# A change to a kernel

A Trainium2 kernel in raw Bass. Each change is traced through the code before it is run; then its result is given, and at the end why.

## The inputs

From the reference program:

~~~python
D_MODEL = 1024
BATCH = 1
SEQ = 1024
DEPTH = 2
CTX_LEN = 256
GRID_W = 64
INNER = D_MODEL
HEAD_DIM = 64
A_WIDTH = INNER // 2
B_WIDTH = INNER - A_WIDTH
B_HEADS = B_WIDTH // HEAD_DIM
B_KV_HEADS = B_HEADS // 4
KV_WIDTH = B_KV_HEADS * HEAD_DIM
CONV_WIDTH = 31
Q_BLOCK = 128
ROPE_THETA = 10000.0
C_WIDTH = INNER // 2
C_GROUPS = 4
C_GROUP_DIM = C_WIDTH // C_GROUPS
D_WIDTH = INNER - C_WIDTH
D_HEADS = D_WIDTH // HEAD_DIM
NA_ROWS = 8
NA_COLS = 16
EPS = 1e-6
NEG_INF = -1e30
N_AB = (DEPTH + 1) // 2
N_CD = DEPTH // 2
AB_Q_OFF = 2 * A_WIDTH
AB_K_OFF = AB_Q_OFF + B_WIDTH
AB_V_OFF = AB_K_OFF + KV_WIDTH
AB_Z_OFF = AB_V_OFF + KV_WIDTH
AB_IN = AB_Z_OFF + INNER
CD_Q_OFF = C_WIDTH
CD_K_OFF = CD_Q_OFF + D_WIDTH
CD_V_OFF = CD_K_OFF + D_WIDTH
CD_Z_OFF = CD_V_OFF + D_WIDTH
CD_IN = CD_Z_OFF + INNER
N_Q_HEADS = 8
N_KV_HEADS = 2
GQA_GROUP = N_Q_HEADS // N_KV_HEADS
WINDOW = 128
ATT_BLOCK = 128
ROPE_BASE = 10000.0
Q_DIM = N_Q_HEADS * HEAD_DIM
SG_GROUPS = 8
def setup_inputs(seed=0):
    out = dict(first_inputs(seed))
    for name, value in second_inputs(seed + 1).items():
        if name != "x":
            out[name + "_2"] = value
    return out
def setup_inputs(seed=0):
    import zlib
    import numpy as np
    out = dict(_drawn_inputs(seed))
    spreads = {}
    factors = {'ctx': 2.861,
     'ab_b_ada': 6.345,
     'ab_norm_g': 4.344,
     'ab_conv_b': 8.0,
     'ab_ln_g': 5.725,
     'ab_ln_b': 8.0,
     'ab_q_norm_g': 8.0,
     'ab_k_norm_g': 8.0,
     'cd_b_ada': 6.418,
     'cd_norm_g': 4.1,
     'cd_rpb': 8.0,
     'ctx_2': 8.21,
     'attn_sink_2': 8.0,
     'b_router_group_2': 18.726,
     'b_router_expert_2': 17.352}
    for name, (base, spread) in spreads.items():
        noise = np.random.default_rng([zlib.crc32(name.encode()), seed]).standard_normal(out[name].shape)
        drawn = base * np.exp(spread * noise) if base else spread * noise
        out[name] = __import__('jax').numpy.asarray(drawn.astype(out[name].dtype))
    for name, factor in factors.items():
        out[name] = (out[name] * factor).astype(out[name].dtype)
    return out
~~~

## The kernel

This version passes the check below. Parts that the changes do not touch are left out, as marked.

~~~python
from contextlib import ExitStack
import numpy as np
import concourse.bass as bass
from concourse import mybir
F32 = mybir.dt.float32
I32 = mybir.dt.int32
ALU = mybir.AluOpType
ACT = mybir.ActivationFunctionType
X_AXIS = mybir.AxisListType.X
P = 128
D = 1024
KT = D // P
S = 1024
# ... lines 14 to 18 left out
NA_ROWS, NA_COLS = 8, 16
RPB_R, RPB_C = 2 * NA_ROWS - 1, 2 * NA_COLS - 1
EPS = 1e-6
NEG = -1e30
SCALE = HEAD ** -0.5
# ... lines 24 to 29 left out
UNIT = KT * 512
# ... lines 31 to 47 left out
def program(nc, t):
    with ExitStack() as ctx:
        def sem(name):
            return ctx.enter_context(nc.semaphore(name))
# ... lines 52 to 54 left out
        def mem(at, *dims, n=P):
            size = int(np.prod(dims))
            a = arena[0:n, at:at + size]
            if len(dims) == 2:
                return a.rearrange("p (a b) -> p a b", a=dims[0])
            if len(dims) == 3:
                return a.rearrange("p (a b c) -> p a b c", a=dims[0], b=dims[1])
            return a
        def bank(i, n=1):
            return banks[:, i * 512:(i + n) * 512]
        XT, HT, HC, YT, YC, XC, RING, KEEP = 0, 8192, 16384, 18432, 26624, 28672, 30720, 38912
        STAGE = words - 3 * UNIT
        x_l, h_l, y_l = (mem(a, KT, S) for a in (XT, HT, YT))
        x_c, h_c, y_c = (mem(a, KT, L) for a in (XC, HC, YC))
        ring = mem(RING, 2, UNIT)
# ... lines 70 to 72 left out
        NMOD = {"ab": (24, 2), "cd": (24, 2), "l0": (48, 2), "l1": (48, 2)}
# ... lines 74 to 79 left out
        SILU = at; at += 32
# ... lines 81 to 94 left out
        ident, ones, eps = c("ident"), c("ones"), c("eps")
        stage_end = sem("stage_end")
        loaded = sem("loaded")
        block = ctx.enter_context(nc.Block())
        def closer(eng):
            at_ = [0]
            def close(name):
                assert STAGES[at_[0]] == name
                at_[0] += 1
# ... lines 104 to 106 left out
        ring_in = [sem(f"ring_in{i}") for i in range(2)]
        unit_used = {}
        units = []
        def add_units(name, mat, numbers, kv=None):
            for j in numbers:
                col = 512 * j - (256 if kv is not None and j > kv else 0)
                units.append((name, j, mat, col, 256 if j == kv else 512))
        add_units("ab_ada", t["ab_w_ada"], range(6))
        add_units("ab_in", t["ab_w_in"], (0, 1, 2, 3), 3)
        add_units("cd_ada", t["cd_w_ada"], range(6))
        add_units("l0_ada", t["w_ada0"], range(12))
        add_units("l1_ada", t["w_ada1"], range(12))
        add_units("ab_in", t["ab_w_in"], (4, 5), 3)
        add_units("ab_out", t["ab_w_out"], range(2))
        add_units("cd_in", t["cd_w_in"], (0,))
        for half in range(2):
            units.append(("four", 2 * half, t["four_cos"], 512 * half, 512))
            units.append(("four", 2 * half + 1, t["four_sin"], 512 * half, 512))
        add_units("cd_in", t["cd_w_in"], range(1, 6))
        add_units("cd_out", t["cd_w_out"], range(2))
        add_units("ev_in", t["w_in_even"], range(4), 1)
        add_units("ev_out", t["w_out_even"], range(2))
        UNITS_TO_MOE0 = len(units)
        add_units("od_in", t["w_in_odd"], range(6))
        add_units("od_out", t["w_out_odd"], range(2))
        unit_no = {(n, j): i for i, (n, j, *_) in enumerate(units)}
        def unit_wait(pe, name, j):
            n = unit_no[(name, j)]
            pe.wait_ge(ring_in[n % 2], 16 * (n // 2 + 1))
            return ring[:, n % 2].rearrange("p (k n) -> p k n", k=KT)
        class Group:
            def __init__(self, unit, cols, rows, kind, dst, **more):
                self.unit, self.cols, self.rows, self.kind, self.dst = unit, cols, rows, kind, dst
                self.more = more
        proj_mm = sem("proj_mm")
        proj_ev = {"A": sem("proj_ev_act"), "D": sem("proj_ev_dve")}
        half_out = sem("half_out")
# ... lines 144 to 146 left out
        class Projection:
            def __init__(self, groups, per_unit, half=None):
                self.groups, self.half = groups, half
                self.mm0 = total["mm"]
                self.half_used, n_times = [], 0
                self.reader, self.nth = [], []
                count = {"A": total["A"], "D": total["D"]}
                for g in groups:
                    e = READER[g.kind]
                    count[e] += 1
                    self.reader.append(e)
                    self.nth.append(count[e])
                    unit_used[unit_no[g.unit]] = (proj_mm, self.mm0 + len(self.reader))
                    if g.kind in ("sigmoid", "silu", "keep"):
                        self.half_used.append(None)
                    if g.kind == "times":
                        self.half_used[n_times] = (proj_ev["D"], count["D"])
                        n_times += 1
                    if g.kind == "silu":
                        total["half"] += 1
                        self.half_used[-1] = (half_out, total["half"])
                total["mm"] += len(groups)
                total["A"], total["D"] = count["A"], count["D"]
            def pe(self, pe):
                for g, grp in enumerate(self.groups):
                    if g == 0 or self.groups[g - 1].unit != grp.unit:
                        wts = unit_wait(pe, *grp.unit)
                    if g >= 8:
                        pe.wait_ge(proj_ev[self.reader[g - 8]], self.nth[g - 8])
                    for k in range(KT):
                        if grp.rows[0] == "tok":
                            _, src, t0, n = grp.rows
                            lhsT, rhs = src[:, k, t0:t0 + P], wts[:, k, grp.cols[0]:grp.cols[1]]
                        else:
                            _, src, t0, n = grp.rows
                            lhsT, rhs = wts[:, k, grp.cols[0]:grp.cols[1]], src[:, k, t0:t0 + n]
                        last = pe.matmul(bank(g % 8)[:, 0:n], lhsT, rhs, start=k == 0, stop=k == KT - 1)
                    last.then_inc(proj_mm, 1)
            def act(self, a):
                halves = 0
                for g, grp in enumerate(self.groups):
# ... lines 188 to 190 left out
                    src = bank(g % 8)[:, 0:n]
                    a.wait_ge(proj_mm, self.mm0 + g + 1)
                    if grp.kind == "copyA":
                        a.activation(grp.dst, src, ACT.Copy).then_inc(proj_ev["A"], 1)
                    elif grp.kind == "gelu":
                        a.activation(grp.dst, src, ACT.Gelu).then_inc(proj_ev["A"], 1)
                    else:
                        if halves >= 4:
                            a.wait_ge(*self.half_used[halves - 4])
                        f = {"sigmoid": ACT.Sigmoid, "silu": ACT.Silu, "keep": ACT.Copy}[grp.kind]
                        a.activation(self.half[:, halves % 4, 0:n], src, f).then_inc(proj_ev["A"], 1)
                        halves += 1
            def dve(self, d):
                halves = 0
                for g, grp in enumerate(self.groups):
                    n = grp.rows[3]
                    src = bank(g % 8)[:, 0:n]
                    if grp.kind == "silu":
                        d.wait_ge(proj_ev["A"], self.nth[g])
                        d.tensor_tensor(grp.dst, grp.dst, self.half[:, halves % 4, 0:n],
                                        ALU.mult).then_inc(half_out, 1)
                        halves += 1
                    if self.reader[g] != "D":
                        continue
                    d.wait_ge(proj_mm, self.mm0 + g + 1)
                    if grp.kind == "copyD":
                        d.tensor_copy(grp.dst, src).then_inc(proj_ev["D"], 1)
                    elif grp.kind == "resid":
                        d.scalar_tensor_tensor(out=grp.dst, in0=src, scalar=grp.more["gate"], in1=grp.dst,
                                               op0=ALU.mult, op1=ALU.add).then_inc(proj_ev["D"], 1)
                    elif grp.kind == "times":
                        d.wait_ge(proj_ev["A"], self.nth[g - grp.more["back"]])
                        d.tensor_tensor(grp.dst, src, self.half[:, halves % 4, 0:n],
                                        ALU.mult).then_inc(proj_ev["D"], 1)
                        halves += 1
# ... lines 226 to 229 left out
        G_U = mem(STAGE, 4, S + L + 2 * (TAPS - 1))
# ... lines 231 to 246 left out
        AB_TMP = STAGE + 7920
# ... lines 248 to 252 left out
        for i, (w_, t0, n) in enumerate(chunks()):
# ... lines 254 to 309 left out
        for i, (w_, t0, n) in enumerate(chunks()):
# ... lines 311 to 324 left out
        prod = mem(STAGE, KT, S + 2)
        gate_b = mem(YT, KT, S)
        for ct in range(KT):
            base = 3 * ct * 128
            for j, kind in ((0, "keep"), (1, "times"), (2, "copyA")):
                u_, c0 = (base + 128 * j) // 512, (base + 128 * j) % 512
                for (w_, t0, n) in chunks(False):
                    dst = prod[:, ct, 1 + t0:1 + t0 + n] if kind == "times" else gate_b[:, ct, t0:t0 + n]
                    g_.append(Group(("od_in", u_), (c0, c0 + 128), ("ch", h_l, t0, n), kind, dst, back=2))
        OD_TMP = STAGE + KT * (S + 2)
        P_OD = Projection(g_, 0, half=mem(OD_TMP, 4, 512))
        P_OD_O = Projection(out_groups("od_out", "l1", 16, False), 0)
        silu_c = mem(SILU, 32)
        mod_mm = sem("mod_mm")
        MODS = [("ab", "ab_ada", "ab_b_ada", 0), ("cd", "cd_ada", "cd_b_ada", 0), ("l0", "l0_ada", "b_ada0", 1),
                ("l1", "l1_ada", "b_ada1", 1)]
        def mod_bank(which):
            a_ = 128 + 2 * sum(NMOD[m[0]][0] for m in MODS[1:which])
            return bank(7)[:, a_:a_ + 2 * NMOD[MODS[which][0]][0]]
# ... lines 344 to 351 stand in the diff
                if ct % 4 == 0:
                    wts = unit_wait(pe, wname, ct // 4)
                for k in range(KT):
                    last = pe.matmul(mod_bank(which)[:, 2 * ct:2 * ct + 2], wts[:, k, ct % 4 * 128:ct % 4 * 128 + 128],
                                     silu_c[:, 16 * blk + 2 * k:16 * blk + 2 * k + 2], start=k == 0,
                                     stop=k == KT - 1)
                if ct % 4 == 3:
                    last.then_inc(mod_mm, 1)
                yield
# ... lines 361 to 367 stand in the diff
            if n == 48:
                todo.append((name + "b", 32, {"l0": "g_norm2_0", "l1": "g_norm2_1"}[name]))
            for out, t0, g in todo:
                link(d.tensor_scalar(gs[out], mod[name][:, t0:t0 + 8], 1.0, None, ALU.add))
                link(d.tensor_tensor(gs[out], gs[out], v(g, 0, 8).unsqueeze(2).broadcast_to([P, 8, 2]), ALU.mult))
        nrm_sq, nrm_mm, nrm_rt, nrm_x, nrm_rc = (sem(s_) for s_ in ("nrm_sq", "nrm_mm", "nrm_rt", "nrm_x", "nrm_rc"))
        nrm_total = [0, 0]
        class Norm:
            def __init__(self, context, scale, shift, final=False):
                self.ch = chunks(context)
                self.scale, self.shift, self.final = scale, shift, final
                self.tiles0, self.ch0 = nrm_total
                nrm_total[0] += KT * len(self.ch)
                nrm_total[1] += len(self.ch)
                self.root = mem(words - 3 * 512, 3, 512)
            def act(self, a):
                for i, (w_, t0, n) in enumerate(self.ch):
# ... lines 385 to 400 left out
            def pe(self, pe):
                for i, (w_, t0, n) in enumerate(self.ch):
                    for k in range(KT):
                        pe.wait_ge(nrm_sq, self.tiles0 + KT * i + k + 1)
                        last = pe.matmul(bank(i)[:, 0:n], ones, h_of[w_][:, k, t0:t0 + n], start=k == 0,
                                         stop=k == KT - 1)
                    last.then_inc(nrm_mm, 1)
            def dve(self, d):
                for i, (w_, t0, n) in enumerate(self.ch):
                    d.wait_ge(nrm_rt, self.ch0 + i + 1)
                    d.reciprocal(self.root[:, i, 0:n], self.root[:, i, 0:n]).then_inc(nrm_rc, 1)
                    d.wait_ge(nrm_rc, self.ch0 + i + 1)
                    for k in range(KT):
                        d.tensor_tensor(h_of[w_][:, k, t0:t0 + n], x_of[w_][:, k, t0:t0 + n],
                                        self.root[:, i, 0:n], ALU.mult).then_inc(nrm_x, 1)
# ... lines 416 to 426 left out
        conv_n = sem("conv_n")
        ln_sq, ln_mm, ln_rt, ln_x, ln_c = (sem(s_) for s_ in ("ln_sq", "ln_mm", "ln_rt", "ln_x", "ln_c"))
        ln_root = mem(STAGE, 3, 512)
        def conv_dve(d):
            n = 0
            for tap in range(TAPS):
                for ct in range(4):
                    for w_, T in ((0, S), (1, L)):
                        out = y_of[w_][:, ct, 0:T]
                        a0 = u_at[w_] - HALF + tap
                        src = G_U[:, ct, a0:a0 + T]
                        wt = v("ab_conv_w", ct * TAPS + tap)
                        if tap == 0:
                            d.tensor_scalar(out, src, wt, v("ab_conv_b", ct), ALU.mult, ALU.add).then_inc(conv_n, 1)
                        else:
                            d.wait_ge(conv_n, n - 7)
                            d.scalar_tensor_tensor(out=out, in0=src, scalar=wt, in1=out, op0=ALU.mult,
# ... lines 444 to 449 stand in the diff
                    last = pe.matmul(bank(i)[:, 0:n], ones, y_of[w_][:, k, t0:t0 + n], start=k == 0, stop=k == 3)
                last.then_inc(ln_mm, 1)
            for i, (w_, t0, n) in enumerate(chunks()):
                for k in range(4):
                    pe.wait_ge(ln_sq, 4 * i + k + 1)
                    last = pe.matmul(bank(3 + i)[:, 0:n], ones, ln_sqr[w_][:, k, t0:t0 + n], start=k == 0,
                                     stop=k == 3)
                last.then_inc(ln_mm, 1)
        ln_sqr = (mem(STAGE + 1536, 4, S), mem(STAGE + 1536 + 4 * S, 4, L))
        def ln_dve(d):
            for i, (w_, t0, n) in enumerate(chunks()):
                d.wait_ge(ln_mm, i + 1)
                for k in range(4):
                    y = y_of[w_][:, k, t0:t0 + n]
                    d.scalar_tensor_tensor(out=y, in0=bank(i)[:, 0:n], scalar=-1.0 / 512, in1=y, op0=ALU.mult,
                                           op1=ALU.add).then_inc(ln_c, 1)
            for i, (w_, t0, n) in enumerate(chunks()):
# ... lines 467 to 470 left out
                for k in range(4):
                    y = y_of[w_][:, k, t0:t0 + n]
                    d.scalar_tensor_tensor(out=y, in0=y, scalar=v("ab_ln_g", k), in1=r, op0=ALU.mult,
                                           op1=ALU.mult).then_inc(ln_x, 1)
# ... lines 475 to 489 left out
        hd_ld, hd_sq, hd_mm, hd_rt, hd_q, hd_sw, hd_done = (
            sem(s_) for s_ in ("hd_ld", "hd_sq", "hd_mm", "hd_rt", "hd_q", "hd_sw", "hd_done"))
# ... lines 492 to 495 left out
        def pieces(i):
            a, b, _ = ab_heads[i]
# ... lines 498 to 517 left out
        def hd_dve(d, link):
            d.wait_ge(hd_ld, 16)
            for i in range(5):
                g = v(ab_heads[i][2])
                for j, (q, t0, n) in enumerate(pieces(i)):
# ... lines 523 to 526 left out
                    d.scalar_tensor_tensor(out=q, in0=q, scalar=g, in1=r, op0=ALU.mult,
                                           op1=ALU.mult).then_inc(hd_q, 1)
# ... lines 529 to 536 left out
        ev_ld, ev_sw, ev_done = sem("ev_ld"), sem("ev_sw"), sem("ev_done")
# ... lines 538 to 547 left out
        def rope_dve(d, link):
            d.wait_ge(ev_ld, 16)
            for i in range(5):
                for j in range(2):
# ... lines 552 to 554 left out
                    link(d.tensor_tensor(ev_tmp, bank(j), rope_e[:, 1, t0:t0 + 512], ALU.mult))
                    link(d.tensor_tensor(q, q, rope_e[:, 0, t0:t0 + 512], ALU.mult))
                    link(d.tensor_tensor(q, q, ev_tmp, ALU.add))
                    d.sem_inc(ev_done, 1)
        s_ready, mx_ready, p_ready = sem("s_ready"), sem("mx_ready"), sem("p_ready")
        pt_ready = sem("pt_ready")
        pt_ev = [sem("pt_ev_dve"), sem("pt_ev_act")]
        pv_done = sem("pv_done")
        o_norm = sem("o_norm")
# ... lines 564 to 570 stand in the diff
                self.s_banks = 3 if self.wide else 2
                self.turn_lag = 4 if self.wide else 3
                self.P = [mem(a_, p_words) for a_ in p_at]
                self.n_pt = n_pt
                self.PT = mem(pt_at, n_pt, 512)
                self.pe_fill, self.dve_fill = pe_fill, dve_fill
                self.O = mem(o_at, 2, 128)
                self.groups = []
                self.of_unit = []
                for i, un in enumerate(units_):
                    mine = [un["chunks"][j:j + 4] for j in range(0, len(un["chunks"]), 4)]
                    self.of_unit.append([len(self.groups) + j for j in range(len(mine))])
                    self.groups += mine
                self.tile_of = []
                n = 0
                for un in units_:
                    self.tile_of.append(n)
                    if un["full"] or un["side"] == 1:
                        n += 1
                self.u0, self.g0, self.t0 = att_total["units"], list(att_total["groups"]), att_total["tiles"]
                att_total["units"] += len(units_)
                att_total["groups"][0] += (len(self.groups) + 1) // 2
                att_total["groups"][1] += len(self.groups) // 2
                att_total["tiles"] += n
            def units_done(self, n):
                return self.u0 + n
# ... lines 597 to 612 left out
            def pe(self, pe, fill=iter(())):
                for i in range(len(self.u) + 4):
                    turn = i - self.turn_lag
                    if i < len(self.u):
                        un = self.u[i]
                        sc = self.scores(i)
                        if i >= 2:
                            pe.wait_ge(p_ready, self.units_done(i - 1))
                        if self.wide and self.ends_tile(turn):
                            self.out_turn(pe, turn, i)
                        for (r0, r1, c0, q, k) in un["scores"]:
                            if self.wide and self.ends_tile(turn) and c0 == 1024:
                                pe.wait_ge(ot_done, self.tiles_done(self.tile_of[turn] + 1))
                            last = pe.matmul(sc[r0:r1, c0:c0 + k.shape[1]], q, k, start=True, stop=True)
                        last.then_inc(s_ready, 1)
                    elif self.wide and self.ends_tile(turn):
                        self.out_turn(pe, turn, i)
                    if 2 <= i < len(self.u) + 2:
# ... lines 631 to 636 stand in the diff
                pb = self.P[i % 3]
                pe.wait_ge(p_ready, self.units_done(i + 1))
                mine = self.of_unit[i]
                def turn(g):
                    before = g - 1 if self.wide else g - 2
                    if before >= 0:
                        pe.wait_ge(pt_ev[before % 2], self.copies_done(before))
                    for j, (c0, K, V) in enumerate(self.groups[g]):
                        last = pe.transpose(self.tbank(g)[0:K, 128 * j:128 * j + 128], pb[:, c0:c0 + K], ident)
                    last.then_inc(pt_ready, 1)
                def values(g):
                    pe.wait_ge(pt_ev[g % 2], self.copies_done(g))
                    if g == mine[0] and i >= 1:
                        pe.wait_ge(o_norm, self.units_done(i))
                    for j, (c0, K, V) in enumerate(self.groups[g]):
                        last = pe.matmul(bank(7)[:, 0:V.shape[1]], self.PT[0:K, g % self.n_pt, 128 * j:128 * j + 128],
                                         V, start=g == mine[0] and j == 0,
# ... lines 654 to 667 stand in the diff
                pe.wait_ge(o_norm, self.units_done(i + 1))
                if tile >= 1:
                    pe.wait_ge(ot_done, self.tiles_done(tile))
                pe.transpose(self.turned(tile, slot), self.O[:, tile % 2], ident).then_inc(ot_ready, 1)
            def dve(self, d, link, fill=iter(())):
                if self.pad:
                    for p in self.P:
                        link(d.memset(p[:, 0:self.pad], 0.0))
                for i in range(len(self.u) + 2):
                    copies = [g for g in self.of_unit[i - 2] if g % 2 == 0] if i >= 2 else []
                    for g in copies[:1]:
                        self.copy(d, g, 0)
                    if i < len(self.u):
                        self.maximum(d, link, i)
                    for g in copies[1:]:
                        self.copy(d, g, 0)
                    for _ in range(self.dve_fill):
                        next(fill, None)
                    if i >= 2:
                        self.divide(d, link, i - 2)
                for _ in fill:
                    pass
            def maximum(self, d, link, i):
                un, sc, pb, st = self.u[i], self.scores(i), self.P[i % 3], stat[:, i % 4]
                d.wait_ge(s_ready, self.units_done(i + 1))
                if i >= 4:
                    d.wait_ge(o_norm, self.units_done(i - 3))
                if un["add"]:
# ... lines 696 to 705 left out
                    src, scale = pb[:, self.pad:self.pad + un["n"]], -1.0
                else:
                    src, scale = sc[:, 0:un["n"]], -SCALE
# ... lines 709 to 711 left out
                d.tensor_scalar(st[:, 1:2], st[:, 0:1], scale, None, ALU.mult).then_inc(mx_ready, 1)
            def divide(self, d, link, i):
                un, st = self.u[i], stat[:, i % 4]
                d.wait_ge(p_ready, self.units_done(i + 1))
# ... lines 716 to 723 left out
                d.tensor_scalar(o, bank(7)[:, 0:o.shape[1]], st[:, 4:5], None, ALU.mult).then_inc(o_norm, 1)
            def copy(self, eng, g, which):
                eng.wait_ge(pt_ready, self.groups_done(g + 1))
                if g >= self.n_pt:
                    eng.wait_ge(pv_done, self.groups_done(g - self.n_pt + 1))
# ... lines 729 to 735 left out
                last.then_inc(pt_ev[which], 1)
            def act(self, a):
                for i in range(len(self.u) + 4):
                    turn = i - self.turn_lag
# ... lines 740 to 745 left out
                    if i < len(self.u):
                        un, st = self.u[i], stat[:, i % 4]
                        pb, n = self.P[i % 3], un["n"]
                        a.wait_ge(mx_ready, self.units_done(i + 1))
                        if i >= 4:
                            a.wait_ge(o_norm, self.units_done(i - 3))
                        if un["add"]:
                            src, scale = pb[:, self.pad:self.pad + n], 1.0
                        else:
                            src, scale = self.scores(i)[:, 0:n], SCALE
# ... lines 756 to 763 left out
            def write(self, a, i, slot):
                tile = self.tile_of[i]
                a.wait_ge(ot_ready, self.tiles_done(tile + 1))
                src = self.turned(tile, slot)
                for (r0, r1, c0, c1, dst) in self.u[i]["dst"]:
                    last = a.activation(dst, src[r0:r1, c0:c1], ACT.Copy)
                last.then_inc(ot_done, 1)
        us = []
        for qb in range(10):
            w_, q0 = qb // 8, 128 * (qb % 8)
            for ct in range(4):
                for side in range(2):
                    r = slice(64 * side, 64 * side + 64)
                    q = y_of[w_][r, 4 + ct, q0:q0 + 128]
                    k0 = 0 if w_ == 0 else S
                    nk = S + L - k0
                    sc, c0 = [], 0
                    while c0 < nk:
                        n = min(512, nk - c0)
                        sc.append((0, 128, c0, q, kT[r, k0 + c0:k0 + c0 + n]))
                        c0 += n
# ... lines 785 to 792 stand in the diff
        for r_ in range(ROWS):
            rs = min(max(r_ - NA_ROWS // 2, 0), ROWS - NA_ROWS)
            for pr in range(4):
                sc = []
                for side in range(2):
                    r = slice(64 * side, 64 * side + 64)
                    q = y_l[r, 4 + pr, GRID * r_:GRID * r_ + GRID]
                    sc.append((64 * side, 64 * side + 64, 0, q, kcd[r, pr, GRID * rs:GRID * rs + 512]))
                    sc.append((64 * side, 64 * side + 64, 512, q, kcd[r, pr, S:S + L]))
# ... lines 802 to 804 left out
                else:
                    ch = [(128 * j, P, vcd[:, rs // 2 + j, cols]) for j in range(4)]
                    ch.append((512, 64, vcd[0:64, rs // 2 + 4, cols]))
# ... lines 808 to 810 left out
                us.append(dict(scores=sc, n=768, s0=0, sink=None, chunks=ch, full=True, side=0,
                               add=[(0, 512, bias[:, pr, d0:d0 + NA_ROWS].rearrange("p a b -> p (a b)")),
# ... lines 813 to 818 left out
        us = []
# ... lines 820 to 841 left out
        f_ld, f_ab, f_abe, f_t, f_te, f_y, f_ye = (sem(s_) for s_ in ("f_ld", "f_ab", "f_abe", "f_t", "f_te", "f_y", "f_ye"))
# ... lines 843 to 850 left out
        def four_pe(pe):
# ... lines 852 to 868 left out
            for half in range(2):
                wts = [unit_wait(pe, "four", 2 * half), unit_wait(pe, "four", 2 * half + 1)]
# ... lines 871 to 880 left out
        def four_dve(d, link):
# ... lines 882 to 884 left out
            d.tensor_scalar(f_m[:, 1], bank(1), -1.0, None, ALU.mult).then_inc(f_abe, 1)
# ... lines 886 to 888 left out
            for pr in range(4):
                d.wait_ge(nb_ld, 16 * (3 + 2 * pr))
                src = hank.rearrange("p (a b) -> p a b", a=RPB_R)[:, :, ::-1]
# ... lines 892 to 894 left out
        nb_ld, nb_use = sem("nb_ld"), sem("nb_use")
        def four_pool(g):
            g.dma_start(m_na, t["na_mask"]).then_inc(nb_ld, 16)
            for pr in range(4):
                if pr:
                    g.wait_ge(nb_use, pr)
                for side in range(2):
                    src = bass.AP(t["rpb_pad"].tensor, (2 * pr + side) * RPB_R * 127,
                                  [[1, GRID], [127, RPB_R], [1, GRID]])
                    g.dma_start(hank[64 * side:64 * side + 64].rearrange("p (a b) -> p a b", a=RPB_R),
                                src).then_inc(nb_ld, 16)
# ... lines 906 to 912 left out
        g_ld, g_sum, g_c, g_sq, g_z, g_b, g_mm, g_ev = (
            sem(s_) for s_ in ("g_ld", "g_sum", "g_c", "g_sq", "g_z", "g_b", "g_mm", "g_ev"))
# ... lines 915 to 934 left out
        def sgu_dve(d, link):
            for j in range(8):
                d.wait_ge(g_sum, j + 1)
                d.tensor_scalar(z_st[:, j, 1:2], z_st[:, j, 0:1], -1.0 / 512, None, ALU.mult).then_inc(g_c, 1)
            d.wait_ge(g_c, 8)
            for j in range(8):
                d.tensor_scalar(zev[:, j], zev[:, j], z_st[:, j, 1:2], None, ALU.add).then_inc(g_c, 1)
# ... lines 942 to 945 left out
            for j in range(8):
                d.scalar_tensor_tensor(out=zev[:, j], in0=zev[:, j], scalar=z_st[:, j, 0:1], in1=g_row,
                                       op0=ALU.mult, op1=ALU.mult).then_inc(g_z, 1)
# ... lines 949 to 978 left out
        def conv3_dve(d, link):
            acc = mem(OD_TMP, 2, S)
            for ct in range(KT):
                a_ = acc[:, ct % 2]
                for tap in range(3):
                    wt = v("conv3_w", 3 * ct + tap)
                    src = prod[:, ct, tap:tap + S]
# ... lines 986 to 1017 left out
        (m_ld, m_lg, m_tt, m_te, m_gx, m_ex, m_mk, m_rk, m_nb, m_pb, m_tab, m_zf, m_sc, m_cc, m_ct, m_cx) = (
            sem("moe_" + s_) for s_ in ("ld", "lg", "tt", "te", "gx", "ex", "mk", "rk", "nb", "pb", "tab",
                                        "zf", "sc", "cc", "ct", "cx"))
        m_zm = sem("moe_zm")
        m_ri, m_rf, m_rt = (sem("moe_" + s_) for s_ in ("ri", "rf", "rt"))
        m_tw = [sem("moe_tw0"), sem("moe_tw1")]
        m_cg = [sem("moe_cg0"), sem("moe_cg1")]
        class Moe:
            def __init__(self, l):
                self.l = l
                s = lambda x: sem(f"moe{l}_{x}")
                self.w_in = [[s(f"w_in{i}{j}") for j in range(3)] for i in range(2)]
                self.ix, self.xg = s("ix"), [s("xg0"), s("xg1")]
                self.xt, self.xe = s("xt"), s("xe")
                self.gg, self.gu = s("gg"), s("gu")
                self.sg, self.hid = s("sg"), s("hid")
                self.yd = s("yd")
                self.ye = [s("ye0"), s("ye1")]
                self.passed = s("passed")
                self.yw = [s("yw0"), s("yw1")]
# ... lines 1038 to 1085 left out
            def route_act(self, a):
                l = self.l
                def exps(which, out, src):
                    a.wait_ge(m_gx, 2 * l + which)
                    a.activation(out, src, ACT.Exp).then_inc(m_ex, 1)
# ... lines 1091 to 1103 left out
            def route_dve(self, d, link):
# ... lines 1105 to 1141 left out
                d.tensor_tensor(r256[2], r256[0], r256[1], ALU.add).then_inc(m_mk, 1)
# ... lines 1143 to 1153 left out
                d.tensor_copy(n_blk, ends[0:32, 1:2].broadcast_to([32, 128])).then_inc(m_nb, 1)
# ... lines 1155 to 1211 left out
            def blocks_pe(self, pe):
# ... lines 1213 to 1217 left out
                with pe.Fori(0, n) as j:
# ... lines 1219 to 1243 left out
                    for s_ in range(2):
                        pe.wait_ge(self.hid, 2 * j + s_ + 3)
                        pe.wait_ge(self.w_in[s_][2], 16 * j + 16)
                        for half in range(2):
                            pe.wait_ge(self.ye[half], 2 * j + s_ + 1)
# ... lines 1249 to 1273 left out
            def blocks_dve(self, d):
# ... lines 1275 to 1278 left out
                with d.Fori(0, n) as j:
# ... lines 1280 to 1285 left out
                    for s_ in range(2):
                        d.wait_ge(self.sg, 2 * j + s_ + 1)
                        d.wait_ge(self.gu, 2 * j + s_ + 3)
                        d.tensor_tensor(hid[:, s_].rearrange("p k n -> p (k n)"), sg[:, s_],
                                        bank(4 + s_)[:, 0:4 * BLK], ALU.mult).then_inc(self.hid, 1)
# ... lines 1291 to 1302 left out
            def sum_dve(self, d, link):
                l = self.l
                for i in range(KT + 1):
                    if i < KT:
# ... lines 1307 to 1310 left out
                        d.scalar_tensor_tensor(out=y_s[:, i % 2], in0=y_g[:, 2 * (i % 2) + 1],
                                               scalar=moe_w[:, 1, i:i + 1], in1=y_s[:, i % 2], op0=ALU.mult,
                                               op1=ALU.add).then_inc(m_cc, 1)
# ... lines 1314 to 1332 left out
        out_done = sem("out_done")
        zeros = mem(STAGE + 10240, D)
        z_set, z_ld = sem("z_set"), sem("z_ld")
        v_chain, at_ld, c2_ld = sem("v_chain"), sem("at_ld"), sem("c2_ld")
        @block.sync
        def _(sp):
# ... lines 1339 to 1342 left out
            for n, (name, j, mat, col, width) in enumerate(units):
# ... lines 1344 to 1346 left out
                if n >= 2:
                    sp.wait_ge(*unit_used[n - 2])
                dst = ring[:, n % 2].rearrange("p (k n) -> p k n", k=KT)[:, :, 0:width]
                sp.dma_start(dst, mat[:, col:col + width].rearrange("(k p) n -> p k n", p=P)
# ... lines 1351 to 1357 left out
        def _(pe):
# ... lines 1359 to 1361 left out
            for _ in mod_pe(pe, 0):
                pass
            close("ab_mod")
            N_AB.pe(pe)
            close("ab_norm")
            P_AB_A.pe(pe)
            close("ab_gated")
            P_AB_Q.pe(pe)
# ... lines 1370 to 1376 stand in the diff
            P_AB_Z.pe(pe)
            close("ab_z")
            P_AB_O.pe(pe)
            close("ab_out")
            N_CD.pe(pe)
            close("cd_norm")
            P_CD_F.pe(pe)
# ... lines 1384 to 1434 left out
        def _(a):
# ... lines 1436 to 1504 left out
        def _(d):
            chain = [0]
            def link(ins):
                chain[0] += 1
                ins.then_inc(v_chain, 1)
# ... lines 1510 to 1514 left out
            close("ab_mod")
            N_AB.dve(d)
            close("ab_norm")
            P_AB_A.dve(d)
            close("ab_gated")
            P_AB_Q.dve(d)
# ... lines 1521 to 1527 stand in the diff
            ln_dve(d)
            close("ab_ln")
            P_AB_Z.dve(d)
            close("ab_z")
            P_AB_O.dve(d)
            close("ab_out")
# ... lines 1534 to 1589 left out
        def _(g):
# ... lines 1591 to 1596 left out
                    g.memset(G_U[:, ct, a0:a0 + n], 0.0)
            close("ab_norm")
            g.memset(zeros, 0.0).then_inc(z_set, 1)
            g.wait_ge(z_set, 1)
            g.dma_start(t["y_tok"].rearrange("(b r) n -> r b n", r=BLK),
                        zeros[0:BLK].unsqueeze(1).broadcast_to([BLK, NBLK, D])).then_inc(z_ld, 16)
            g.wait_ge(z_ld, 16)
# ... lines 1604 to 1609 stand in the diff
            g.dma_start(x_c, t["ctx"].rearrange("(k p) n -> p k n", p=P)).then_inc(c2_ld, 16)
            g.wait_ge(c2_ld, 16)
            close("ab_z")
            close("ab_out")
            close("cd_norm")
            close("cd_f")
            four_pool(g)
            close("cd_four")
# ... lines 1618 to 1719 left out
def kernel(**inp):
# ... lines 1721 to 1749 left out
    arrays.update(
# ... lines 1751 to 1753 left out
        cd_w_ada=x["cd_w_ada"][0], cd_w_in=x["cd_w_in"][0], cd_w_out=x["cd_w_out"][0],
        w_four=x["cd_w_fourier"][0],
        rpb_pad=np.pad(x["cd_rpb"][0][:, :, ::-1], ((0, 0), (0, 0), (48, 48))),
        w_ada0=x["w_ada_2"][0], w_ada1=x["w_ada_2"][1],
# ... lines 1758 to 1776 left out
~~~

## The check

Each version is built for the chip and then run in the instruction-level simulator with its race detector on. The run must end, and the outputs must be finite and agree with the reference within bounds. A version can fail by a data race, a semaphore race, a deadlock, NaN or inf, wrong values, a read of memory that it has not written, or a refusal by the build. The simulator fills memory that was never written with NaN and refuses most reads of bytes that still belong to an earlier tile.

## Change 1, to the kernel above

~~~diff
--- before.py
+++ after.py
@@ -344,8 +344,58 @@
         def mod_units(which):
             return sum(NMOD[m[0]][0] // 4 for m in MODS[:which])
         for i, m_ in enumerate(MODS):
-            for j in range(NMOD[m_[0]][0] // 4):
+            for j in range(NMOD[m_[0]][0] // 4 if i == 0 else 0):
                 unit_used[unit_no[(m_[1], j)]] = (mod_mm, mod_units(i) + j + 1)
+        MOD_ITEMS = [(i, j, half, col) for i, j in [(1, j) for j in range(6)] + [(2, j) for j in range(4)]
+                     for half in range(2) for col in range(2)]
+        PAIRED = len(MOD_ITEMS)
+        MOD_ITEMS += [(i, j, None, 0) for i, j in [(2, j) for j in range(4, 12)] + [(3, j) for j in range(12)]]
+        mod_v, mod_col = sem("mod_v"), sem("mod_col")
+        mod_acc = mem(XC + 1280, 3, 256)
+        mod_to = mem(STAGE + 3 * UNIT - 4, 3)
+        mod_to_set = sem("mod_to_set")
+        for n, (i, j, half, col) in enumerate(MOD_ITEMS):
+            unit_used[unit_no[(MODS[i][1], j)]] = (mod_v, KT * (n + 1)) if n < PAIRED else (mod_col, n + 1)
+        mod_at = [0]
+        def mod_sum_dve(d):
+            mod_at[0] = 0
+            for n, (i, j, half, col) in enumerate(MOD_ITEMS):
+                wts = unit_wait(d, MODS[i][1], j)
+                if 3 <= n < PAIRED:
+                    d.wait_ge(mod_col, n - 2 if n % 2 == 0 else n - 1)
+                for k in range(KT):
+                    at_ = 16 * MODS[i][3] + 2 * k + col
+                    s_k = silu_c[:, at_:at_ + 1]
+                    w_k = wts[:, k, 256 * half:256 * half + 256] if n < PAIRED else wts[:, k]
+                    acc = mod_acc[:, n % 3] if n < PAIRED else wts[:, 0]
+                    if k == 0:
+                        d.tensor_scalar(acc, w_k, s_k, None, ALU.mult).then_inc(mod_v, 1)
+                    else:
+                        d.wait_ge(mod_v, KT * n + k)
+                        d.scalar_tensor_tensor(out=acc, in0=w_k, scalar=s_k, in1=acc, op0=ALU.mult,
+                                               op1=ALU.add).then_inc(mod_v, 1)
+                    mod_at[0] += 1
+                    yield
+        def mod_col_pe(pe):
+            for n, (i, j, half, col) in enumerate(MOD_ITEMS):
+                if n >= PAIRED:
+                    yield
+                pe.wait_ge(mod_v, KT * (n + 1))
+                if col == 1:
+                    for h in range(2):
+                        at_ = 2 * (4 * j + 2 * half + h)
+                        for c_ in range(2):
+                            last = pe.matmul(mod_bank(i)[:, at_:at_ + 2],
+                                             mod_acc[:, (n - 1 + c_) % 3, 128 * h:128 * h + 128],
+                                             mod_to[:, 1 - c_:3 - c_], start=c_ == 0, stop=c_ == 1)
+                    last.then_inc(mod_col, 2)
+                elif n >= PAIRED:
+                    src = ring[:, unit_no[(MODS[i][1], j)] % 2, 0:512]
+                    for h in range(4):
+                        last = pe.matmul(mod_bank(i)[:, 2 * (4 * j + h):2 * (4 * j + h) + 2],
+                                         src[:, 128 * h:128 * h + 128], ones[:, 0:2], start=True, stop=True)
+                    last.then_inc(mod_col, 1)
+                yield
         def mod_pe(pe, which):
             name, wname, _, blk = MODS[which]
             for ct in range(NMOD[name][0]):
@@ -361,7 +411,10 @@
         def mod_dve(d, link, which):
             name, _, bname, _ = MODS[which]
             n = NMOD[name][0]
-            d.wait_ge(mod_mm, mod_units(which + 1))
+            if which == 0:
+                d.wait_ge(mod_mm, mod_units(1))
+            else:
+                d.wait_ge(mod_col, len(MOD_ITEMS))
             b = v(bname, 0, n).unsqueeze(2).broadcast_to([P, n, 2])
             link(d.tensor_tensor(mod[name], mod_bank(which).rearrange("p (a b) -> p a b", b=2), b, ALU.add))
             todo = [(name, 8, {"ab": "ab_norm_g", "cd": "cd_norm_g", "l0": "g_norm1_0", "l1": "g_norm1_1"}[name])]
@@ -444,6 +497,15 @@
                                                    op1=ALU.add).then_inc(conv_n, 1)
                         n += 1
                         yield
+        def conv_and_mods(d):
+            mods, conv = mod_sum_dve(d), conv_dve(d)
+            while True:
+                for _ in range(KT if mod_at[0] < PAIRED * KT else KT // 2):
+                    next(mods, None)
+                for _ in range(3 if mod_at[0] <= PAIRED * KT else 4):
+                    if next(conv, conv) is conv and mod_at[0] == KT * len(MOD_ITEMS):
+                        return
+                yield
         def ln_pe(pe):
             for i, (w_, t0, n) in enumerate(chunks()):
                 for k in range(4):
@@ -564,7 +626,7 @@
         ot_ready, ot_done = sem("ot_ready"), sem("ot_done")
         att_total = {"units": 0, "groups": [0, 0], "tiles": 0}
         class Attention:
-            def __init__(self, units_, s_words, p_words, p_at, pt_at, n_pt, o_at, pad, pe_fill=0, dve_fill=0):
+            def __init__(self, units_, s_words, p_words, p_at, pt_at, n_pt, o_at, pad, pe_fill=False, dve_fill=0):
                 self.u = units_
                 self.pad = pad
                 self.wide = s_words > 1024
@@ -631,6 +693,8 @@
                         self.weigh(pe, i - 2, fill)
                     if not self.wide and self.ends_tile(turn):
                         self.out_turn(pe, turn, i)
+                if self.pe_fill:
+                    pe.wait_ge(o_norm, self.units_done(len(self.u)))
                 for _ in fill:
                     pass
             def weigh(self, pe, i, fill):
@@ -654,14 +718,15 @@
                                          stop=g == mine[-1] and j == len(self.groups[g]) - 1)
                     last.then_inc(pv_done, 1)
                 turn(mine[0])
-                if self.pe_fill:
-                    if i >= 1:
-                        pe.wait_ge(o_norm, self.units_done(i))
-                    for _ in range(self.pe_fill):
+                for g in mine[1:] + [None]:
+                    if g is not None:
+                        turn(g)
+                    if self.pe_fill and g == (mine + [None])[1]:
+                        if i >= 1:
+                            pe.wait_ge(o_norm, self.units_done(i))
                         next(fill, None)
-                for g in mine[1:]:
-                    turn(g)
-                    values(g - 1)
+                    if g is not None:
+                        values(g - 1)
                 values(mine[-1])
             def out_turn(self, pe, i, slot):
                 tile = self.tile_of[i]
@@ -785,8 +850,8 @@
                     ch = [(128 * j, P, vv[:, k0 // 128 + j, r]) for j in range(nk // 128)]
                     us.append(dict(scores=sc, n=nk, s0=0, add=None, sink=None, chunks=ch, full=False, side=side,
                                    dst=[(0, 128, 0, 128, y_of[w_][:, 4 + ct, q0:q0 + 128])]))
-        A_AB = Attention(us, 1280, 1280, (AB_TMP, AB_TMP + 1280, XC), AB_TMP + 2560, 3, AB_TMP + 4096, 0, pe_fill=2,
-                         dve_fill=4)
+        A_AB = Attention(us, 1280, 1280, (AB_TMP, AB_TMP + 1280, XC), AB_TMP + 2560, 3, AB_TMP + 4096, 0, pe_fill=True,
+                         dve_fill=1)
         bias_at = YC
         bias = mem(YC, 4, RPB_R, GRID)
         us = []
@@ -1370,7 +1435,7 @@
             close("ab_qkv")
             hd_pe(pe)
             close("ab_heads")
-            A_AB.pe(pe, (step for i in (1, 2, 3) for step in mod_pe(pe, i)))
+            A_AB.pe(pe, mod_col_pe(pe))
             close("ab_attn")
             ln_pe(pe)
             close("ab_ln")
@@ -1521,7 +1586,7 @@
             close("ab_qkv")
             hd_dve(d, link)
             close("ab_heads")
-            A_AB.dve(d, link, conv_dve(d))
+            A_AB.dve(d, link, conv_and_mods(d))
             close("ab_attn")
             for i in (1, 2, 3):
                 mod_dve(d, link, i)
@@ -1604,6 +1669,9 @@
             close("ab_gated")
             g.dma_start(rope, t["rope_ab"].rearrange("p (a b) -> p a b", a=2)).then_inc(hd_ld, 16)
             close("ab_qkv")
+            g.memset(mod_to, 0.0).then_inc(mod_to_set, 1)
+            g.wait_ge(mod_to_set, 1)
+            g.memset(mod_to[:, 1:2], 1.0)
             close("ab_heads")
             close("ab_attn")
             close("ab_ln")
~~~

### Trace

1. Hunks in order.
- Bookkeeping: `unit_used` through `mod_mm` only for `ab`; 60 `MOD_ITEMS` with `mod_v`, `mod_col`; `mod_acc` at XC+1280 (768 words), `mod_to` at STAGE+12284 (3 words).
- `mod_sum_dve` multiplies ring weights on VectorE; `mod_col_pe` sums over partitions into bank 7.
- `mod_dve` waits on `mod_col` for which ≥ 1.
- `conv_and_mods` mixes the convolution with the mod work.
- `Attention`: `pe_fill` becomes a flag, with one fill step per `weigh` and a closing `o_norm` wait.
- `A_AB` takes `pe_fill=True, dve_fill=1`; the two callers pass new generators.
- GpSimd sets `mod_to` in stage `ab_heads`.

2. Item counts. Paired: 6 cd units and 4 l0 units, each half × col, give 40, so `PAIRED` = 40. Unpaired: 8 + 12 = 20. `mod_col` gains 2 at each odd paired n, so it equals n+1 there and 40 after n=39; each later item adds 1, ending at 60 = `len(MOD_ITEMS)`. Both waits on the total agree. The `ab` path still waits for `mod_units(1)` = 6, and `mod_pe(pe, 0)` still supplies it.

3. Arithmetic. `mod_to` becomes [0,1,0]. For c_=0 the slice 1:3 is [1,0]; for c_=1 the slice 0:2 is [0,1]. With the two accumulators as stationary operand, output column 0 sums the col-0 accumulator over partitions and column 1 sums the col-1 one. `(n - 1 + c_) % 3` names those two buffers. Chunk 4j+2half+h covers all 24 cd chunks and the first 16 of l0. Unpaired items cover l0 chunks 16 to 47 and all 48 of l1, so no column of `mod_bank` stays unwritten.

4. Unpaired items use col 0 only and `ones[:, 0:2]`, which duplicates the result. Does anyone need the second column there? `od_in` uses `chunks(False)` and `P_OD_O` passes False, so l1 appears to be latent only. The l0 chunks 0 to 15 (shift and scale of norm 1) stay paired, so a context norm still has both columns. The l0 gate's use for context is in left-out lines. `ones` holds 1.0, since `ln_dve` divides its sum by 512 separately.

5. Memory. XC holds 8·256 = 2048 words; the third P buffer takes 1280, and `mod_acc` fills exactly 1280 to 2048. `x_c` is reloaded only after `close("ab_ln")`. The attention O buffer ends at 7920+4096+256 = 12272 from STAGE; `mod_to` starts at 12284 and ends at 12287, inside 12288. `Norm.root` covers those words, but in other stages. The scratch of `ab_heads` is left out, so a collision there cannot be excluded by a printed line.

6. Who orders `mod_to`? The first memset is waited on through `mod_to_set` before the second one writes column 1. The second carries no increment and relies on `close("ab_heads")`. The body of `close` is left out; the G_U halo memset likewise carries no increment and reaches `conv_dve` through stage closes.

7. Ring slots. A paired unit's last item is 4u+3, and `unit_used` ends as `(mod_v, 8(n+1))`: all VectorE reads of it are counted, and PE does not read that slot. For an unpaired unit VectorE writes `wts[:, 0]` in place, PE reads it after `mod_v` ≥ 8(n+1), and SP reloads after `mod_col` ≥ n+1. The chain closes. Each k ≥ 1 waits for `KT * n + k`, so the read-after-write on the accumulator has the wait that the Trainium skill demands between dependent VectorE instructions.

8. Reuse of `mod_acc`. Item n overwrites the buffer of n−3. For even n, n−3 is odd and its pair gives n−2; for odd n, the pair (n−3, n−2) gives n−1. The code waits for exactly those. At n=3 it waits for 2, from pair (0,1).

9. Does that wait deadlock? VectorE iteration i runs item i for i < 40; PE runs item m in `weigh(m)`, at PE iteration m+2. At odd i VectorE needs `weigh(i-2)`'s fill point. PE gets there after turn(mine[0]), turn(mine[1]), `o_norm` of unit i−3 (divided in iteration i−1) and `mod_v` of item i−2 (iteration i−2). The even-group copies and `maximum(i)` come before the fill on VectorE. For i=3: groups 3,4,5; copy(4) waits for turn(4), the fill follows, pair (0,1) gives 2, item 3 proceeds, then divide(1). For even groups first (0,1,2) copy(2) already waits for a turn beyond PE's fill. No cycle.

10. Second half. From iteration 40 VectorE does 4 mod operations per step, so item 40 finishes at iteration 41. PE yields twice per item: `weigh(40)` only yields, `weigh(41)` runs item 40 and raises `mod_col` to 41. Item 42 starts at iteration 44 and its ring load needs 41, from PE iteration 43. Item 59 finishes at iteration 79 and runs in `weigh(79)`. Context units have one group: `mine[1:] + [None]` is [None], the fill fires once, then `values(mine[-1])`. Units are 10·4·2 = 80.

11. Ending of the VectorE generator. 40 steps × 8 = 320, 40 × 4 = 160. Convolution: 31·4·2 = 248 = 40·3 + 32·4, finished at step 72. At step 80 `mod_at` is 480 and it returns. The loop has 82 iterations; nothing is left over.

12. Bank 7. The Trainium skill says a starting matmul clears the written bits of the whole bank in its quadrants, so a fill between two `values` calls would spoil the attention sum. The condition `g == (mine + [None])[1]` fires after turn(mine[1]) and before values(mine[0]); for three groups the next two trips do not fire. VectorE's read of unit i−1 is finished by `pe.wait_ge(o_norm, self.units_done(i))`, so there is no same-bank collision either. The trailing drain waits for all units. mod columns 128 to 367 are clear of attention's columns from 0, and each pair's two matmuls are adjacent.

13. Builder rules. `last.then_inc(mod_col, 2)` is the one compute increment of 2. The Trainium skill lists compute semaphores as incrementing by 1, which leaves a small risk of refusal. Apart from the matmul outputs in bank 7, the operands are fp32 SBUF, with partition 0 starts and [P,1] scalars.

14. Weighing: no printed line yields a fault. The riskiest new access is the starting mod matmul in bank 7 beside attention's accumulation, closed by the fill condition together with the `o_norm` wait. Remaining doubt lies in the left-out `ab_heads` scratch, `close`, and context use of later l0 columns. The forecast is a pass.

Verdict before the run: it passes the check (chance of passing: 80 in 100).

### Result

The version passed the check.

## Why change 1 passed

A near version deadlocked:

~~~text
DeadlockException: Deadlock detected!
simulate(): machine quiescent with 52 timeline(s) still parked — deadlock:
  core 0 I-10710: parked on SemWait { wait: SyncWait { sync_type: semaphore, id: 136, ant_name: Some("pt_ready"), wait_mode: sem_ge_imm, wait_value: Some(4), wait_reg: None }, receive_overhead_ns: 4 }
  core 0 I-1176: parked on SemWait { wait: SyncWait { sync_type: semaphore, id: 109, ant_name: Some("mod_v"), wait_mode: sem_ge_imm, wait_value: Some(8), wait_reg: None }, receive_overhead_ns: 29 }
[cut]
~~~

From that version to this one (the hunks that bear on the fault; 3 others are left out):

~~~diff
--- before.py
+++ after.py
@@ -347,66 +347,53 @@
             for j in range(NMOD[m_[0]][0] // 4 if i == 0 else 0):
                 unit_used[unit_no[(m_[1], j)]] = (mod_mm, mod_units(i) + j + 1)
-        MOD_ITEMS = []
-        for j in range(6):
-            MOD_ITEMS += [(1, j, half, col) for half in range(2) for col in range(2)]
-            MOD_ITEMS += [(2 + u // 12, u % 12, None, 0) for u in range(4 * j, 4 * j + 4)]
-        mod_v, mod_p, mod_col = sem("mod_v"), sem("mod_p"), sem("mod_col")
+        MOD_ITEMS = [(i, j, half, col) for i, j in [(1, j) for j in range(6)] + [(2, j) for j in range(4)]
+                     for half in range(2) for col in range(2)]
+        PAIRED = len(MOD_ITEMS)
+        MOD_ITEMS += [(i, j, None, 0) for i, j in [(2, j) for j in range(4, 12)] + [(3, j) for j in range(12)]]
+        mod_v, mod_col = sem("mod_v"), sem("mod_col")
         mod_acc = mem(XC + 1280, 3, 256)
-        mod_summed = []
-        acc_free = {}
-        ops, halves = [0, 0], []
+        mod_to = mem(STAGE + 3 * UNIT - 4, 3)
+        mod_to_set = sem("mod_to_set")
         for n, (i, j, half, col) in enumerate(MOD_ITEMS):
-            ops[i > 1] += KT if i == 1 else 4
-            mod_summed.append((mod_p if i > 1 else mod_v, ops[i > 1]))
-            unit_used[unit_no[(MODS[i][1], j)]] = (mod_v, ops[0]) if i == 1 else (mod_col, n + 1)
-            if i == 1:
-                if len(halves) >= 3:
-                    acc_free[n] = halves[-3] + 1
-                halves.append(n)
-        def mod_input(i, col):
-            a_ = 16 * MODS[i][3]
-            return silu_c[:, a_:a_ + 2 * KT].rearrange("p (k c) -> p k c", c=2)[:, :, col]
+            unit_used[unit_no[(MODS[i][1], j)]] = (mod_v, KT * (n + 1)) if n < PAIRED else (mod_col, n + 1)
+        mod_at = [0]
         def mod_sum_dve(d):
-            for at_, n in enumerate(halves):
-                i, j, half, col = MOD_ITEMS[n]
+            mod_at[0] = 0
+            for n, (i, j, half, col) in enumerate(MOD_ITEMS):
                 wts = unit_wait(d, MODS[i][1], j)
-                if n in acc_free:
-                    d.wait_ge(mod_col, acc_free[n])
-                acc, s_ = mod_acc[:, at_ % 3], mod_input(i, col)
+                if 3 <= n < PAIRED:
+                    d.wait_ge(mod_col, n - 2 if n % 2 == 0 else n - 1)
                 for k in range(KT):
-                    w_k = wts[:, k, 256 * half:256 * half + 256]
+                    at_ = 16 * MODS[i][3] + 2 * k + col
+                    s_k = silu_c[:, at_:at_ + 1]
+                    w_k = wts[:, k, 256 * half:256 * half + 256] if n < PAIRED else wts[:, k]
+                    acc = mod_acc[:, n % 3] if n < PAIRED else wts[:, 0]
                     if k == 0:
-                        d.tensor_scalar(acc, w_k, s_[:, k:k + 1], None, ALU.mult).then_inc(mod_v, 1)
+                        d.tensor_scalar(acc, w_k, s_k, None, ALU.mult).then_inc(mod_v, 1)
                     else:
-                        d.wait_ge(mod_v, KT * at_ + k)
-                        d.scalar_tensor_tensor(out=acc, in0=w_k, scalar=s_[:, k:k + 1], in1=acc, op0=ALU.mult,
+                        d.wait_ge(mod_v, KT * n + k)
+                        d.scalar_tensor_tensor(out=acc, in0=w_k, scalar=s_k, in1=acc, op0=ALU.mult,
                                                op1=ALU.add).then_inc(mod_v, 1)
+                    mod_at[0] += 1
                     yield
-        def mod_sum_pool(g):
-            done = [0]
-            def step(ins):
-                done[0] += 1
-                ins.then_inc(mod_p, 1)
-                g.wait_ge(mod_p, done[0])
-            for i, j, half, col in MOD_ITEMS:
-                if i > 1:
-                    wts = unit_wait(g, MODS[i][1], j)
-                    s_ = mod_input(i, col).unsqueeze(2).broadcast_to([P, KT, 512])
-                    step(g.tensor_tensor(wts, wts, s_, ALU.mult))
-                    for m in (4, 2, 1):
-                        step(g.tensor_tensor(wts[:, 0:m], wts[:, 0:m], wts[:, m:2 * m], ALU.add))
         def mod_col_pe(pe):
             for n, (i, j, half, col) in enumerate(MOD_ITEMS):
-                pe.wait_ge(*mod_summed[n])
-                if i == 1:
-                    src, ct0, m = mod_acc[:, halves.index(n) % 3], 4 * j + 2 * half, 2
-                else:
-                    src, ct0, m = ring[:, unit_no[(MODS[i][1], j)] % 2, 0:512], 4 * j, 4
-                for h in range(m):
-                    at_ = 2 * (ct0 + h) + col
-                    w_ = 1 if i == 1 else 2
-                    last = pe.matmul(mod_bank(i)[:, at_:at_ + w_], src[:, 128 * h:128 * h + 128],
-                                     ones[:, 0:w_], start=True, stop=True)
-                last.then_inc(mod_col, 1)
+                if n >= PAIRED:
+                    yield
+                pe.wait_ge(mod_v, KT * (n + 1))
+                if col == 1:
+                    for h in range(2):
+                        at_ = 2 * (4 * j + 2 * half + h)
+                        for c_ in range(2):
+                            last = pe.matmul(mod_bank(i)[:, at_:at_ + 2],
+                                             mod_acc[:, (n - 1 + c_) % 3, 128 * h:128 * h + 128],
+                                             mod_to[:, 1 - c_:3 - c_], start=c_ == 0, stop=c_ == 1)
+                    last.then_inc(mod_col, 2)
+                elif n >= PAIRED:
+                    src = ring[:, unit_no[(MODS[i][1], j)] % 2, 0:512]
+                    for h in range(4):
+                        last = pe.matmul(mod_bank(i)[:, 2 * (4 * j + h):2 * (4 * j + h) + 2],
+                                         src[:, 128 * h:128 * h + 128], ones[:, 0:2], start=True, stop=True)
+                    last.then_inc(mod_col, 1)
                 yield
         def mod_pe(pe, which):
@@ -512,12 +499,12 @@
                         yield
         def conv_and_mods(d):
-            steps = [mod_sum_dve(d), conv_dve(d)]
-            while steps:
-                for one in list(steps):
-                    for _ in range(3):
-                        if next(one, steps) is steps:
-                            steps.remove(one)
-                            break
-                        yield
+            mods, conv = mod_sum_dve(d), conv_dve(d)
+            while True:
+                for _ in range(KT if mod_at[0] < PAIRED * KT else KT // 2):
+                    next(mods, None)
+                for _ in range(3 if mod_at[0] <= PAIRED * KT else 4):
+                    if next(conv, conv) is conv and mod_at[0] == KT * len(MOD_ITEMS):
+                        return
+                yield
         def ln_pe(pe):
             for i, (w_, t0, n) in enumerate(chunks()):
@@ -732,12 +719,13 @@
                     last.then_inc(pv_done, 1)
                 turn(mine[0])
-                for g in mine[1:]:
-                    turn(g)
-                    if self.pe_fill and g == mine[1]:
+                for g in mine[1:] + [None]:
+                    if g is not None:
+                        turn(g)
+                    if self.pe_fill and g == (mine + [None])[1]:
                         if i >= 1:
                             pe.wait_ge(o_norm, self.units_done(i))
-                        if i % 4 < self.pe_fill:
-                            next(fill, None)
-                    values(g - 1)
+                        next(fill, None)
+                    if g is not None:
+                        values(g - 1)
                 values(mine[-1])
             def out_turn(self, pe, i, slot):
@@ -863,6 +851,6 @@
                     us.append(dict(scores=sc, n=nk, s0=0, add=None, sink=None, chunks=ch, full=False, side=side,
                                    dst=[(0, 128, 0, 128, y_of[w_][:, 4 + ct, q0:q0 + 128])]))
-        A_AB = Attention(us, 1280, 1280, (AB_TMP, AB_TMP + 1280, XC), AB_TMP + 2560, 3, AB_TMP + 4096, 0, pe_fill=3,
-                         dve_fill=6)
+        A_AB = Attention(us, 1280, 1280, (AB_TMP, AB_TMP + 1280, XC), AB_TMP + 2560, 3, AB_TMP + 4096, 0, pe_fill=True,
+                         dve_fill=1)
         bias_at = YC
         bias = mem(YC, 4, RPB_R, GRID)
~~~

The tightest place is the fill in `weigh`. After two `turn` calls PE stops on `pe.wait_ge(mod_v, KT * (n + 1))`, with its third `turn` still to come. VectorE, in an even-first unit, issues both copies before its fill, so `copy` of the third group waits for that third `turn`. The item must therefore be summed in an earlier VectorE iteration.

The near version gave six fill steps per iteration, three mod and three conv. Iterations 0 and 1 left `mod_v` at 6. PE parked on 8, the printed `mod_v` wait. VectorE in iteration 2 likely parked in `copy(2)`, needing `pt_ready` 3, which the cut message does not show. The printed `pt_ready` wait for 4 is likely ScalarE's copy of group 3.

Now `for _ in range(KT if mod_at[0] < PAIRED * KT else KT // 2)` with `dve_fill=1` issues eight mod steps per iteration, so `mod_v` is 8 after iteration 0 and item m is issued in iteration m, two before it can block. At half rate, the extra `yield` for `n >= PAIRED` keeps this: item 40 ends in iteration 41 and is read by `weigh(41)`.

The deciding rule comes from the code: both queues issue in order, so two waits, one in each queue, may not each depend on work placed behind the other.

The trace in hindsight. Step 9 decided it: it listed PE's fill as needing "`mod_v` of item i−2 (iteration i−2)" and saw that `copy(2)` waits for a turn beyond the fill. Step 10 carried this through the half-rate items, and step 12 closed the bank 7 accumulation. 

The run settles, for the build and simulator, step 13's doubt about `last.then_inc(mod_col, 2)`, step 5's doubt about the `ab_heads` scratch and step 4's about later l0 columns, within the check's bounds. Step 6 rested on the left-out body of `close`; the race detector reported nothing there. What the chip does with an increment of 2 is not run.

To carry over. When background work is interleaved into two in-order engine queues, count for the first trips how much the producer has issued before its next wait on the consumer, and check that this reaches the value on which the consumer's fill waits; repeat the count where the pace changes.
